# A change to a kernel

A Trainium2 kernel in raw Bass. Each change is traced through the code before it is run; then its result is given, and at the end why.

## The inputs

From the reference program:

~~~python
D_MODEL = 1024
BATCH = 1
SEQ = 512
DEPTH = 2
N_A_LAYERS = DEPTH // 2
N_B_LAYERS = DEPTH - N_A_LAYERS
HEAD_DIM = 64
SB_HEADS = D_MODEL // HEAD_DIM
NSA_HEADS = D_MODEL // HEAD_DIM
NSA_KV_GROUPS = 4
NSA_HPG = NSA_HEADS // NSA_KV_GROUPS
CMP_LEN = 32
CMP_STRIDE = 16
CMP_HIDDEN = 256
SEL_LEN = 64
SEL_TOPK = 16
WINDOW = 512
D_FF = 4 * D_MODEL
ROPE_THETA = 500000.0
ROT_DIM = HEAD_DIM // 4
Q_BLOCK = 128
NORM_EPS = 1e-5
NEG = -1e30
FORCED_SCORE = 1e6
DEPTH_2 = 1
MIX_WIDTH = D_MODEL
SWA_Q_HEADS = 8
SWA_KV_HEADS = 2
SWA_GROUP = SWA_Q_HEADS // SWA_KV_HEADS
WINDOW_2 = 128
BLOCK = 128
DIFF_HEADS = 4
DIFF_VDIM = 2 * HEAD_DIM
SWA_Q_COLS = SWA_Q_HEADS * HEAD_DIM
SWA_KV_COLS = SWA_KV_HEADS * HEAD_DIM
DIFF_QK_COLS = DIFF_HEADS * 2 * HEAD_DIM
DIFF_V_COLS = DIFF_HEADS * DIFF_VDIM
IN_COLS = SWA_Q_COLS + 2 * SWA_KV_COLS + 2 * DIFF_QK_COLS + DIFF_V_COLS
SWA_OUT = SWA_Q_HEADS * HEAD_DIM
DIFF_OUT = DIFF_HEADS * DIFF_VDIM
MEM_LEN = 256
CROSS_HEADS = 4
def setup_inputs(seed=0):
    out = dict(first_inputs(seed))
    for name, value in second_inputs(seed + 1).items():
        if name != "x":
            out[name + "_2"] = value
    return out
def setup_inputs(seed=0):
    import zlib
    import numpy as np
    out = dict(_drawn_inputs(seed))
    spreads = {}
    factors = {'kv_norm': 8.0,
     'nsa_gate_b': 4.53,
     'g_mix_2': 4.641,
     'sinks_2': 8.0,
     'lambda_q1_2': 6.379,
     'lambda_k1_2': 4.569,
     'lambda_k2_2': 4.039,
     'g_diff_2': 5.433,
     'g_cross_2': 8.0,
     'g_mem_2': 8.0,
     'g_mlp_2': 10.011,
     'g_final_2': 8.33}
    for name, (base, spread) in spreads.items():
        noise = np.random.default_rng([zlib.crc32(name.encode()), seed]).standard_normal(out[name].shape)
        drawn = base * np.exp(spread * noise) if base else spread * noise
        out[name] = __import__('jax').numpy.asarray(drawn.astype(out[name].dtype))
    for name, factor in factors.items():
        out[name] = (out[name] * factor).astype(out[name].dtype)
    return out
~~~

## The kernel

This version passes the check below. Parts that the changes do not touch are left out, as marked.

~~~python
import concourse.bass as bass
from concourse import mybir
from concourse.alu_op_type import AluOpType as ALU
from contextlib import ExitStack
import numpy as np
F32 = mybir.dt.float32
F32R = mybir.dt.float32r
I32 = mybir.dt.int32
ACT = mybir.ActivationFunctionType
AXL = mybir.AxisListType
P = 128
S = 512
D = 1024
KT = D // P
QT = S // P
MEM = 256
HD = 64
BLK = 256
CH = 4
NCMP = 31
# ... lines 21 to 23 left out
BIG = 3e38
# ... lines 25 to 35 left out
NBLK = 0
# ... lines 37 to 40 left out
def build_program(nc, dram, out):
    b = FIRST
    with ExitStack() as ctx:
        base = [(nc.sbuf_base + 63) // 64 * 64]
        def place(name, shape, dt=F32, at=None):
            size = 4 * int(np.prod(shape[1:]))
            size = (size + 31) // 32 * 32
            if at is None:
                at = base[0]
                base[0] += size
            return nc.alloc_sbuf_tensor_at(name, shape, dt, offset=at)
        def sem(name):
            return ctx.enter_context(nc.semaphore(name))
        KB = 1024
        x = place("x_res", [P, KT, S])
        HOFF = base[0]
        h_hi = place("h_hi", [P, KT, S], F32R)
        h_lo = place("h_lo", [P, KT, S], F32R)
        w_raw = place("w_raw", [P, 2, KT, BLK])
        w_hi = place("w_hi", [P, 2, KT, BLK], F32R)
        w_lo = place("w_lo", [P, 2, KT, BLK], F32R)
        OOFF = base[0]
        o_hi = place("o_hi", [P, KT, S], F32R)
        o_lo = place("o_lo", [P, KT, S], F32R)
        AOFF = base[0]
        base[0] += 48 * KB
        NOFF = base[0]
        nrm = place("nrm", [P, 2, S])
        rstd = place("rstd", [P, S])
        XOFF = base[0]
# ... lines 71 to 99 left out
        rcol = place("rcol", [P, QT])
        gain12 = place("gain12", [P, KT])
        hid_buf = place("hid_buf", [P, 2, S], at=NOFF)
        lamw = place("lamw", [P, 4, HD], at=AOFF + 32 * KB)
        lams = place("lams", [P, 8], at=AOFF + 34 * KB)
        lamp = place("lamp", [P, HD], at=AOFF + 35 * KB)
        assert base[0] <= nc.sbuf_usable_end, (base[0], nc.sbuf_usable_end)
        sb_qk = place("sb_qk", [P, 24, S], at=AOFF)
        left = place("left", [P, 3, 2, 5 * P], at=HOFF)
        leftT = place("leftT", [P, 2, 2, 5 * P], at=HOFF + 15 * KB)
        v_steps = place("v_steps", [P, 2, QT, P], at=HOFF + 25 * KB)
# ... lines 111 to 116 stand in the diff
        k_slc = place("k_slc", [P, 4, S], at=AOFF + 32 * KB)
        k_win = place("k_win", [P, 4, S], at=AOFF + 40 * KB)
        q_plain = place("q_plain", [P, KT, S], at=AOFF)
        q_rot = place("q_rot", [P, KT, S], at=AOFF + 16 * KB)
        n_probs = place("n_probs", [P, 4, 2, 5 * P], at=HOFF)
        n_probsT = place("n_probsT", [P, 2, 2, 5 * P], at=HOFF + 20 * KB)
        cmpT = place("cmpT", [P, 2, S], at=NOFF + KB)
        cstat = place("cstat", [P, 4, 16], at=NOFF)
        cpre, cwork, cexpb = (place("c" + n, [P, 2 * BLK], at=OOFF + 2 * i * KB) for i, n in enumerate(("pre", "work", "expb")))
        cact = place("cact", [P, 2, 4 * NCMP], at=OOFF + 6 * KB)
        cval = place("cval", [P, 2, 4, 4, NCP], at=OOFF + 16 * KB)
        gates_T = place("gates_T", [P, S], at=OOFF + 24 * KB)
        rope_t = place("rope_t", [P, 2, S], at=NOFF)
        angle = place("angle", [P, 2, S], at=OOFF + 8 * KB)
# ... lines 131 to 150 left out
        x_probsT = place("x_probsT", [P, 2, 2, S], at=AOFF + 40 * KB)
        macc = place("macc", [P, MEM], at=AOFF)
        msq = place("msq", [P, MEM], at=AOFF + 2 * KB)
        mrstd = place("mrstd", [P, MEM], at=AOFF + KB)
        ps = ctx.enter_context(nc.psum_tensor("ps", [P, 8, S], F32))
        flat = ps[:, :, :].rearrange("p a b -> p (a b)")
        raw_landed = [sem("raw_landed0"), sem("raw_landed1")]
        hi_ready, split_ready = sem("hi_ready"), sem("split_ready")
        tile_done, tile_free = sem("tile_done"), sem("tile_free")
        x_landed = [sem("x_landed%d" % i) for i in range(4)]
        first_landed, const_landed, mem_landed, pos_landed = sem("first_landed"), sem("const_landed"), sem("mem_landed"), sem("pos_landed")
        out_stored, shifted, dup_k, dup_a = sem("out_stored"), sem("shifted"), sem("dup_k"), sem("dup_a")
        sq_ready, acc_ready, sum_done = sem("sq_ready"), sem("acc_ready"), sem("sum_done")
        std_ready, rstd_ready, rhi_ready, r_ready = sem("std_ready"), sem("rstd_ready"), sem("rhi_ready"), sem("r_ready")
# ... lines 165 to 171 stand in the diff
            "s", "mx", "nm", "p", "rc", "pn", "t", "c0", "c1", "pv", "ohi", "olo"))
        n_s, n_mx, n_nm, n_p, n_rc, n_pn, n_pv, n_ohi, n_olo = (sem("n_" + n) for n in (
            "s", "mx", "nm", "p", "rc", "pn", "pv", "ohi", "olo"))
        n_t, n_c0, n_c1 = sem("n_t"), sem("n_c0"), sem("n_c1")
        b_added, b_hi, b_split, half_ready, cgel, cexp, ccmp, ccmp_done = (sem("c_" + n) for n in (
            "add", "bhi", "bsplit", "half", "gel", "exp", "cmp", "done"))
        cturned = sem("c_turned")
        rope_mm, rope_a, rope_b, rope_ready = sem("rope_mm"), sem("rope_a"), sem("rope_b"), sem("rope_ready")
        gsum, gexp, g_ready, lam_s, lam_e, consts_ready = sem("gsum"), sem("gexp"), sem("g_ready"), sem("lam_s"), sem("lam_e"), sem("consts_ready")
        trig_v, trig_a = sem("trig_v"), sem("trig_a")
        r_swapped, r_parts, r_turned = sem("r_swapped"), sem("r_parts"), sem("r_turned")
        f_s, f_mx, f_low, f_bias, f_snk, f_p, f_den, f_rc, f_scaled, f_a, f_t, f_c0, f_c1, f_pv, f_hi, f_lo = (sem("f_" + n) for n in (
            "s", "mx", "low", "bias", "snk", "p", "den", "rc", "scaled", "a", "t", "c0", "c1", "pv", "hi", "lo"))
        d_od, d_squared, d_summed, d_std, d_rstd, d_scaled, d_turned, d_hi, d_lo = (sem("d_" + n) for n in (
            "od", "squared", "summed", "std", "rstd", "scaled", "turned", "hi", "lo"))
        def wait(eng, s, value):
            if not isinstance(value, int) or value > 0:
                eng.wait_ge(s, value)
        def f32(ap):
            return ap.bitcast(F32)
# ... lines 192 to 198 left out
        NORMS = dict(
            mix0=norm(None, [x_split(g_of("mix0"))], [(x, S, None, acc)], "T"),
            mlp0=norm(b["sb_o"], [x_split(g_of("mlp0"))], [(x, S, None, acc)], "T"),
            kv=norm(b["kv"] - 4, [x_split(g_of("kv"))], [(x, S, None, acc)], "TN"),
            mlp1=norm(b["nsa_o"], [x_split(g_of("mlp1"))], [(x, S, None, acc)], "T"),
            mix2=norm(b["in"] - 4, [x_split(gain12)], [(x, S, None, acc), (x, S, g_of("final1"), acc2)], "double"),
            mem=norm(None, [], [], "memory"),
            cross=norm(b["out"], [x_split(g_of("cross"))], [(x, S, None, acc)], "T"),
            mlp2=norm(b["co"], [x_split(g_of("mlp2"))], [(x, S, None, acc)], "T"),
            final2=norm(NBLK - 4, [], [(x, S, None, acc)], "T"))
        counts = [0, 0, 0]
        for i, k in enumerate(NORMS.values()):
            k.update(i=i, h0=counts[0], s0=counts[1], a0=counts[2])
            counts[0] += KT * len(k["splits"])
# ... lines 213 to 222 stand in the diff
                act.activation(hi[:, t, 0:n], src[:, t, :], ACT.Copy, scale=g[:, t:t + 1]).then_inc(hhi_ready, 1)
            m = len(k["squares"])
            for p, (src, n, g, into) in enumerate(k["squares"] if squares else []):
                if t > 0:
                    wait(act, acc_ready, k["a0"] + m * (t - 1) + p)
                act.activation((into if t == 0 else sq)[:, 0:n], src[:, t, :], ACT.Square,
                               scale=1.0 if g is None else g[:, t:t + 1]).then_inc(sq_ready, 1)
        def vector_tile(dve, name, t, squares=True, splits=True):
            k = NORMS[name]
            m = len(k["splits"])
            for p, (src, n, g, hi, lo) in enumerate(k["splits"] if splits else []):
                dve.wait_ge(hhi_ready, k["h0"] + m * t + p + 1)
                dve.scalar_tensor_tensor(out=lo[:, t, 0:n], in0=src[:, t, :], scalar=g[:, t:t + 1], in1=f32(hi[:, t, 0:n]),
                                         op0=ALU.mult, op1=ALU.subtract).then_inc(h_ready, 1)
            m = len(k["squares"])
            for p, (src, n, g, into) in enumerate(k["squares"] if squares else []):
                dve.wait_ge(sq_ready, k["s0"] + m * t + p + 1)
                if t > 0:
                    wait(dve, acc_ready, k["a0"] + m * (t - 1) + p)
                    dve.tensor_tensor(into[:, 0:n], into[:, 0:n], sq[:, 0:n], ALU.add).then_inc(acc_ready, 1)
            if k["parts"] == "double" and t == KT - 1:
                dve.wait_ge(acc_ready, k["a1"] - 1)
                dve.scalar_tensor_tensor(out=acc2, in0=acc, scalar=EPS, in1=acc2, op0=ALU.mult, op1=ALU.add).then_inc(acc_ready, 1)
        def scalar_memory(act, first, n):
            for t in range(first, first + n):
                act.wait_ge(mem_landed, 16)
                act.activation(m_hi[:, t, :], mem[:, t, :], ACT.Copy, scale=g_of("mem")[:, t:t + 1]).then_inc(mem_hi, 1)
                wait(act, mem_added, t - 1)
                act.activation((macc if t == 0 else msq)[:, :], mem[:, t, :], ACT.Square).then_inc(mem_squared, 1)
        def vector_memory(dve, first, n):
            for t in range(first, first + n):
                dve.wait_ge(mem_hi, t + 1)
                dve.scalar_tensor_tensor(out=m_lo[:, t, :], in0=mem[:, t, :], scalar=g_of("mem")[:, t:t + 1], in1=f32(m_hi[:, t, :]),
                                         op0=ALU.mult, op1=ALU.subtract).then_inc(mem_split, 1)
                dve.wait_ge(mem_squared, t + 1)
                if t > 0:
                    wait(dve, mem_added, t - 1)
                    dve.tensor_tensor(macc[:, :], macc[:, :], msq[:, :], ALU.add).then_inc(mem_added, 1)
        MEMORY_TILES = {0: (0, 2), 1: (2, 3), 2: (5, 3)}
        def tensor_root(pe, name):
            k = NORMS[name]
            wait(pe, std_ready, k["i"])
            if k["parts"] == "memory":
                pe.wait_ge(mem_added, KT - 1)
                columns, tokens = macc, 2
            else:
                pe.wait_ge(acc_ready, k["a1"])
                mm = pe.matmul(ps[:, 4, :], ones[:, :], acc, start=True, stop=True)
                columns, tokens = acc, QT
# ... lines 272 to 280 left out
        def scalar_root(act, name):
            k = NORMS[name]
            if name == "mix0":
                for t in range(KT):
                    scalar_tile(act, name, t, splits=False)
            act.wait_ge(sum_done, k["i"] + 1)
            root = lambda dst, src, e=0: act.activation(dst, src, ACT.Sqrt, bias=eps_c[:, e:e + 1], scale=1.0 / D)
            if k["parts"] == "double":
                root(sq, ps[:, 4, :])
                root(rcol[:, :], ps[:, 6, 0:QT], 1)
                root(rstd[:, :], ps[:, 5, :], 1).then_inc(std_ready, 1)
                return
            if k["parts"] == "memory":
                root(mrstd[:, :], ps[:, 5, 0:MEM])
                root(rcol[:, 0:2], ps[:, 6, 0:2]).then_inc(std_ready, 1)
                return
            if k["parts"] == "TN":
                root(rcol[:, :], ps[:, 6, 0:QT])
            root(rstd[:, :], ps[:, 4, :]).then_inc(std_ready, 1)
        def vector_root(dve, name):
            k = NORMS[name]
            if name == "mix0":
                for t in range(KT):
                    vector_tile(dve, name, t, splits=False)
            dve.wait_ge(std_ready, k["i"] + 1)
            if k["parts"] != "T":
                n = 2 if k["parts"] == "memory" else QT
                dve.reciprocal(rcol[:, 0:n], rcol[:, 0:n])
            r = mrstd if k["parts"] == "memory" else rstd
            dve.reciprocal(r[:, :], r[:, :]).then_inc(rstd_ready, 1)
            dve.wait_ge(rstd_ready, k["i"] + 1)
# ... lines 312 to 318 left out
        def vector_place(dve, name, root, first=0, n=KT):
# ... lines 320 to 331 left out
        def block_steps(eng, n, step, ahead=0):
# ... lines 333 to 343 left out
        def scalar_split(act, blk, par, half):
            act.wait_ge(raw_landed[par], 16 * half + 16)
            wait(act, tile_done, 2 * blk - 2)
            act.activation(w_hi[:, par, :, :], w_raw[:, par, :, :], ACT.Copy).then_inc(hi_ready, 1)
        def vector_split(dve, blk, par):
            dve.wait_ge(hi_ready, blk + 1)
            dve.tensor_tensor(w_lo[:, par, :, :], w_raw[:, par, :, :], f32(w_hi[:, par, :, :]), ALU.subtract).then_inc(split_ready, 1)
# ... lines 351 to 358 left out
        def three(pe, o, l_hi, l_lo, r_hi, r_lo, first, last):
            pe.matmul(o, l_hi, r_hi, start=first, stop=False)
            pe.matmul(o, l_hi, r_lo, start=False, stop=False)
            return pe.matmul(o, l_lo, r_hi, start=False, stop=last)
        def tensor_block_T(pe, blk, par, r_hi, r_lo, n, ready=None, tiles=(0, 1), root=None, order=tuple(range(KT)), last=None, inner=None):
            pe.wait_ge(split_ready, blk + 1)
            for j in tiles:
                if inner is not None and j == 1:
                    inner(pe)
                pe.wait_ge(tile_free, 2 * blk + j + 1)
                for k in order:
                    if last is not None and j == 0 and k in last:
                        last[k]()
                    if ready is not None and j == 0:
                        wait(pe, *(ready(k) if callable(ready) else (ready[0], ready[1] + ready[2] * k + 1)))
                    w = slice(j * P, j * P + P)
                    mm = three(pe, ps[:, 2 * par + j, 0:n], w_hi[:, par, k, w], w_lo[:, par, k, w],
                               r_hi[:, k, 0:n], r_lo[:, k, 0:n], k == order[0], k == order[-1])
                mm.then_inc(tile_done, 1)
                if root is not None and j == (NORMS[root]["parts"] == "double"):
                    tensor_root(pe, root)
        def tensor_block_N(pe, blk, par, plan):
            a_hi, a_lo = (m_hi, m_lo) if plan is MEMORY else (h_hi, h_lo)
            pe.wait_ge(split_ready, blk + 1)
            for j, parts in plan:
                pe.wait_ge(tile_free, 2 * blk + j + 1)
# ... lines 385 to 389 left out
                mm.then_inc(tile_done, 1)
# ... lines 391 to 393 left out
        def ready(name, split=0):
            return (h_ready, NORMS[name]["h0"] + split, len(NORMS[name]["splits"]))
# ... lines 396 to 398 left out
        def tensor_linear_T(pe, first, n, r_hi, r_lo, tokens=S, ready=None, root=None, between=None, order=tuple(range(KT)), last=None):
            def step(i, u):
                head = isinstance(i, int) and i + u == 0
# ... lines 402 to 406 left out
        def tensor_linear_N(pe, first, n, plan, between=None):
# ... lines 408 to 411 left out
        def scalar_linear(act, first, n, root=None, between=None):
# ... lines 413 to 418 left out
        def vector_linear(dve, first, n, evacuate, root=None, between=None):
            def step(i, u):
# ... lines 421 to 423 left out
                for j in (0, 1):
                    dve.wait_ge(tile_done, 2 * (first + 2 * i + u) + j + 1)
                    evacuate(i, u, j, 2 * ((first + u) % 2) + j).then_inc(tile_free, 1)
# ... lines 427 to 436 left out
        def vector_residual(dve, name):
            first = NORMS[name]["first"]
            for q in range(4):
                next_split(dve, "vector", first, 0, q)
                for j in (0, 1):
                    t = 2 * q + j
                    dve.wait_ge(tile_done, 2 * first + t + 1)
                    dve.tensor_tensor(x[:, t, :], ps[:, 2 * ((first + q) % 2) + j, :], x[:, t, :], ALU.add).then_inc(tile_free, 1)
                    vector_tile(dve, name, t)
                if name == "cross" and q in MEMORY_TILES:
                    vector_memory(dve, *MEMORY_TILES[q])
        def to_T(dve, dst, n=S, root=rstd):
            return lambda i, u, j, bank: dve.tensor_tensor(dst[:, 4 * i + 2 * u + j, 0:n], ps[:, bank, 0:n], root[:, 0:n], ALU.mult)
        def to_N(dve, dst):
            def evacuate(i, u, j, bank):
                return dve.tensor_tensor(dst[:, 2 * j:2 * j + 2, span(BLK * (2 * i + u), BLK)],
# ... lines 453 to 522 stand in the diff
        BLOCKS = (((0, 0), (0, 3), (1, 3), (2, 3), (3, 3)), ((0, 1), (0, 2), (1, 1), (1, 2), (2, 2)))
        def segment(k, i):
            t = TILES[k % 2][i]
            at = P * (TILES[k % 2][0] + 1) if i else 0
            return t, at, P * (t + 1)
        EARLY = 2
        def left_of(k):
            return left_early[:, k, :, :] if k < EARLY else left[:, k % 3, :, :]
        def steps_of(p):
            return v_early if p == 0 else v_steps[:, p % 2, :, :]
        def score_bank(k):
            return 4 if k < EARLY else 0
        def tensor_sb(pe):
# ... lines 536 to 577 left out
            def first_scores(pe):
                pe.wait_ge(tile_free, 4 + 2 * (b["sb_qkv"] + 8))
                pe.wait_ge(k_begun, 1)
                scores(0)
            def rest():
# ... lines 583 to 585 left out
                pe.wait_ge(tile_free, 4 + 2 * b["sb_o"])
# ... lines 587 to 600 left out
        def scalar_sb(act):
            def beta(k):
                wait(act, k_t, k - 2)
                for i in (0, 1):
                    t, at, w = segment(k, i)
                    act.wait_ge(k_s, 2 * k + i + 1)
                    bank = score_bank(k) + 2 * i
                    act.activation(left_of(k)[:, :, at:at + w], ps[:, bank:bank + 2, 0:w], ACT.Sigmoid,
                                   scale=-HD ** -0.5).then_inc(k_left, 1)
            def copy(k):
                act.wait_ge(k_t, k + 1)
                wait(act, k_pv, k - 1)
                ins = act.activation(leftT[:, k % 2, :, :].rearrange("p a b -> p (a b)"), flat[:, 4 * S:4 * S + 10 * P],
                                     ACT.Copy, bias=-1.0)
                p = k // 2 + 1
                if p < PAIRS:
                    j = 2 * (k % 2)
                    ins = act.activation(v_steps[:, p % 2, j:j + 2, :].rearrange("p a b -> p (a b)"),
# ... lines 619 to 639 left out
        def vector_sb(dve):
# ... lines 641 to 645 left out
            def low(k):
# ... lines 647 to 671 left out
        SCORE_BANK, TURN_BANK = 4, 6
        VALUE_BANK = (0, 2, 2, 4)
# ... lines 674 to 719 left out
        def scalar_cross(act):
            def expo(h):
                act.wait_ge(c_nm, h + 1)
                wait(act, c_t, h - 1)
                for t in range(QT):
                    ins = act.activation(x_probs[:, h % 2, t, :], ps[:, SCORE_BANK + t // 2, MEM * (t % 2):MEM * (t % 2) + MEM], ACT.Exp,
                                         scale=MEM ** -0.5, bias=x_bias[:, h, t:t + 1], accum_out=x_sum[:, h, t:t + 1])
# ... lines 727 to 731 left out
            def high(h):
                act.wait_ge(c_pv, h + 1)
                for mt in range(2):
                    ins = act.activation(o_hi[:, 2 * h + mt, :], ps[:, VALUE_BANK[h] + mt, :], ACT.Copy)
# ... lines 736 to 750 left out
        def vector_cross(dve):
# ... lines 752 to 764 left out
            def low(h):
                dve.wait_ge(c_ohi, h + 1)
                for mt in range(2):
                    t = 2 * h + mt
                    ins = dve.tensor_tensor(o_lo[:, t, :], ps[:, VALUE_BANK[h] + mt, :], f32(o_hi[:, t, :]), ALU.subtract)
# ... lines 770 to 790 left out
        def pool_cross(pool):
            for h in range(HEADS):
                pool.wait_ge(c_rc, h + 1)
                for t in range(QT):
                    ins = pool.tensor_scalar(x_probs[:, h % 2, t, :], x_probs[:, h % 2, t, :], x_rcp[:, h, t:t + 1], None, ALU.mult)
                ins.then_inc(c_pn, 1)
        ND, NF = 8, 16
        def bank(n, i, e):
# ... lines 799 to 817 left out
        def tensor_mixed(pe):
            def scores(n):
                if n == ND:
                    pe.wait_ge(dup_a, 64)
                for i in (0, 1):
                    t, at, k0, w = part(n, i)
# ... lines 824 to 899 left out
        def scalar_mixed(act):
            def expo(n):
# ... lines 902 to 907 left out
                for i in (0, 1):
                    t, at, k0, w = part(n, i)
                    for e in (0, 1):
                        ins = act.activation(f_probs[:, n % 4, e, at:at + w], f_probs[:, n % 4, e, at:at + w], ACT.Exp, scale=-1.0,
# ... lines 912 to 942 left out
        def vector_mixed(dve):
            def largest(n):
                wait(dve, f_t, n - 3)
                for i in (0, 1):
                    t, at, k0, w = part(n, i)
# ... lines 948 to 950 left out
                    for e in (0, 1):
                        ins = dve.tensor_tensor_reduce(f_probs[:, n % 4, e, at:at + w], ps[:, bank(n, i, e), off:off + w], mask, -HD ** -0.5, BIG,
# ... lines 953 to 985 left out
            def output(n):
                if n % 2 == 0:
                    return
                if n < ND:
                    h = n // 2
                    dve.wait_ge(f_pv, n + 1)
                    dve.tensor_copy(od[:, h, :], ps[:, 6 + h % 2, :]).then_inc(d_od, 1)
                    if h == 3:
                        dve.wait_ge(d_od, 4)
                        for t in range(QT):
                            tile = od[:, h, P * t:P * t + P]
                            ins = dve.tensor_tensor_reduce(d_sq[:, P * t:P * t + P], tile, tile, 1.0, 0.0, ALU.mult, ALU.add,
                                                           d_sum[:, h, t:t + 1])
                        ins.then_inc(d_summed, 1)
                    return
                p = n // 2 - 4
                dve.wait_ge(f_hi, p + 1)
                dve.tensor_tensor(o_lo[:, p, :], ps[:, 6 + p % 2, :], f32(o_hi[:, p, :]), ALU.subtract).then_inc(f_lo, 1)
            def sums(h):
                dve.wait_ge(d_squared, h + 1)
                dve.tensor_reduce(d_sum[:, h, :], d_sq[:, :].rearrange("p (a b) -> p a b", a=QT), AXL.X,
                                  ALU.add).then_inc(d_summed, 1)
# ... lines 1008 to 1058 left out
        NSA = []
# ... lines 1060 to 1271 left out
        def scalar_swap(act, first, n):
            for k in range(first, first + n):
                act.wait_ge(tile_free, 4 + 2 * b["in"] + k + 1)
                wait(act, r_turned, k - 3)
                for to, at, sign in HALVES:
                    ins = act.activation(swapped[to:to + 32, k % 4, :], inp[at:at + 32, k, :], ACT.Copy, scale=sign)
# ... lines 1278 to 1286 left out
        def tensor_compress(pe):
            for c in range(2):
                for half in range(2):
                    blk = b["cmp"] + 2 * c + half
# ... lines 1291 to 1349 left out
        def vector_rows(c):
            def low(dve):
# ... lines 1352 to 1389 left out
        def vector_turned(dve):
# ... lines 1391 to 1393 left out
            for m in range(2):
                four = ps[:, 6, TC * (2 + m):TC * (3 + m)].rearrange("p (g n) -> p g n", g=4).unsqueeze(2).broadcast_to([P, 4, 4, NCMP])
                ins = dve.tensor_copy(cval[:, m, :, :, 0:NCMP], four)
# ... lines 1397 to 1452 left out
        def vector_gates(dve):
            gb = gate_b[:, :].unsqueeze(1).broadcast_to([P, QT, 48])
            blk = b["gate"]
# ... lines 1456 to 1509 left out
        def _(pe):
# ... lines 1511 to 1513 left out
            for q, behind, inner in ((8, None, None), (9, first_values, None), (10, first_scores, None), (11, None, second_scores)):
                blk = b["sb_qkv"] + q
# ... lines 1516 to 1537 left out
            gate, par = b["gate"], b["gate"] % 2
# ... lines 1539 to 1552 left out
            blk = b["in"] + 6
# ... lines 1554 to 1613 left out
        def _(dve):
            for _ in range(4):
                dve.engine_nop().then_inc(tile_free, 1)
# ... lines 1617 to 1627 left out
            for q in range(4):
                blk = b["sb_qkv"] + 8 + q
                next_split(dve, "vector", b["sb_qkv"] + 8, 0, q)
                for j in (0, 1):
                    if q == 3:
                        scan(j)
                    dve.wait_ge(tile_done, 2 * blk + j + 1)
                    value_tile(q // 2, q % 2, j, 2 * (blk % 2) + j).then_inc(tile_free, 1)
# ... lines 1636 to 1677 left out
            vector_linear(dve, b["ckv"], 4, to_T(dve, c_k, MEM, mrstd), root="mem",
                          between={1: lambda dve: vector_root(dve, "cross")})
            def memory_v(i, u, j, bank):
                return dve.tensor_scalar(c_v[:, j, span(BLK * (2 * i + u), BLK)], ps[:, bank, 0:BLK], rcol[:, j:j + 1], None, ALU.mult)
            vector_linear(dve, b["ckv"] + 4, 4, memory_v)
            vector_linear(dve, b["cq"], 4, to_T(dve, c_q), between=vector_cross(dve))
            vector_residual(dve, "mlp2")
            vector_mlp(dve, 2, "mlp2", "final2")
            vector_root(dve, "final2")
            vector_place(dve, "final2", rstd[:, :])
def weight_blocks(w):
# ... lines 1689 to 1698 stand in the diff
    m = np.zeros((P, P), np.float32)
    for p in range(P):
        d = p % period
        if d < half:
            m[p + half, p] = -1.0
        elif d < 2 * half:
            m[p - half, p] = 1.0
    return m
def constants():
    f = np.float32
    q, k = np.arange(P)[:, None], np.arange(P)[None, :]
# ... lines 1710 to 1772 left out
~~~

## The check

Each version is built for the chip and then run in the instruction-level simulator with its race detector on. The run must end, and the outputs must be finite and agree with the reference within bounds. A version can fail by a data race, a semaphore race, a deadlock, NaN or inf, wrong values, a read of memory that it has not written, or a refusal by the build. The simulator fills memory that was never written with NaN and refuses most reads of bytes that still belong to an earlier tile.

## Change 1, to the kernel above

~~~diff
--- before.py
+++ after.py
@@ -111,6 +111,13 @@
         v_tile = place("v_tile", [P, 2, S], at=NOFF)
         left_early = place("left_early", [P, 2, 2, 5 * P], at=OOFF + 16 * KB)
         v_early = place("v_early", [P, QT, P], at=OOFF + 26 * KB)
+        tok_raw = place("tok_raw", [P, 4, 4, BLK], at=AOFF)
+        tok_lo = place("tok_lo", [P, 4, 4, BLK], F32R, at=AOFF)
+        tok_hi = place("tok_hi", [P, 4, 4, BLK], F32R, at=AOFF + 16 * KB)
+        sum_raw = place("sum_raw", [P, 4, 4, P], at=AOFF + 32 * KB)
+        sum_lo = place("sum_lo", [P, 4, 4, P], F32R, at=AOFF + 32 * KB)
+        sum_hi = place("sum_hi", [P, 4, 4, P], F32R, at=AOFF + 40 * KB)
+        first_product = place("first_product", [P, BLK], at=XOFF)
         e_cmp = place("e_cmp", [P, 2, 4, S], at=AOFF)
         kv_nat = place("kv_nat", [P, 8, S], at=AOFF + 16 * KB)
         b_raw = place("b_raw", [P, 16, 4, NCMP], at=AOFF + 40 * KB)
@@ -165,7 +172,11 @@
         mem_hi, mem_split, mem_squared, mem_added, final1_ready = (sem(n) for n in (
             "mem_hi", "mem_split", "mem_squared", "mem_added", "final1_ready"))
         hhi_ready, h_ready, xn_ready = sem("hhi_ready"), sem("h_ready"), sem("xn_ready")
-        hid_y, hid_hi, hid_ready = sem("hid_y"), sem("hid_hi"), sem("hid_ready")
+        hid_y, hid_hi, hid_ready, hid_scaled = sem("hid_y"), sem("hid_hi"), sem("hid_ready"), sem("hid_scaled")
+        tok_made, tok_gained, tok_high, tok_ready = sem("tok_made"), sem("tok_gained"), sem("tok_high"), sem("tok_ready")
+        sums_made, sums_high, plain_high, plain_ready = sem("sums_made"), sem("sums_high"), sem("plain_high"), sem("plain_ready")
+        product_done, product_copied, product_added = sem("product_done"), sem("product_copied"), sem("product_added")
+        late_done, late_free = sem("late_done"), sem("late_free")
         k_mask, k_s, k_left, k_scan, k_v, k_first, k_begun, k_t, k_c, k_pv, k_hi, k_lo = (sem("k_" + n) for n in (
             "mask", "s", "left", "scan", "v", "first", "begun", "t", "c", "pv", "hi", "lo"))
         c_s, c_mx, c_nm, c_p, c_rc, c_pn, c_t, c_c0, c_c1, c_pv, c_ohi, c_olo = (sem("x_" + n) for n in (
@@ -213,10 +224,12 @@
             counts[1] += KT * len(k["squares"])
             counts[2] += max(0, KT - 1) * len(k["squares"]) + (k["parts"] == "double")
             k["a1"] = counts[2]
-        def scalar_tile(act, name, t, squares=True, splits=True):
+        def scalar_tile(act, name, t, squares=True, splits=True, final=None):
             k = NORMS[name]
             if name == "mix0":
                 act.wait_ge(x_landed[t // 2], 16)
+            elif final is not None:
+                act.wait_ge(*final)
             else:
                 act.wait_ge(tile_free, 4 + 2 * k["first"] + t + 1)
             for src, n, g, hi, lo in k["splits"] if splits else []:
@@ -453,70 +466,255 @@
                                          ps[:, bank, :].rearrange("p (a b) -> p a b", a=2),
                                          rcol[:, 2 * j:2 * j + 2].unsqueeze(2).broadcast_to([P, 2, BLK]), ALU.mult)
             return evacuate
-        def chunk_steps(eng, body):
-            body(0)
-            with eng.Fori(1, CH - 1) as c:
-                body(c)
-            body(CH - 1)
+        SLOTS = 32
+        PLAIN = 3
+        SEVENS = 16 - PLAIN
+        HIDDEN = {slot: slot for slot in range(PLAIN)}
+        HIDDEN.update({PLAIN + 1 + 2 * n: PLAIN + n for n in range(SEVENS)})
+        OUTPUT = {slot: v for v, slot in enumerate(slot for slot in range(SLOTS) if slot not in HIDDEN)}
+        LATE = 14
+        def seven(slot):
+            return slot in HIDDEN and HIDDEN[slot] >= PLAIN
+        def extra_bank(slot):
+            return 4 + 2 * (slot % 2)
+        def quarter(j, half, w):
+            return w[:, 4 * half:4 * half + 4, P * j:P * j + P]
+        def output_bank(blk, slot, i):
+            return 2 * (blk % 2) + i if i < 2 else extra_bank(slot) + i - 2
         def tensor_mlp(pe, m, name):
             first = b["mlp%d" % m]
-            def body(c):
-                start = isinstance(c, int) and c == 0
-                for q in range(4):
-                    head = start and q == 0
-                    tensor_block_T(pe, first + 8 * c + q, (first + q) % 2, h_hi, h_lo, S, ready(name) if head else None,
+            def product(bank, half, left, right):
+                at = BLK * half
+                for k in range(4):
+                    mm = three(pe, ps[:, bank, at:at + BLK], left[0][:, k, :], left[1][:, k, :], right[0][:, k, :], right[1][:, k, :],
+                               k == 0, k == 3)
+                return mm
+            def seven_products(slot):
+                blk = first + slot
+                par = blk % 2
+                n = SEVENS * m + HIDDEN[slot] - PLAIN
+                weights = lambda j, half: (quarter(j, half, w_hi[:, par, :, :]), quarter(j, half, w_lo[:, par, :, :]))
+                tokens = lambda half, side: (h_hi[:, 4 * half:4 * half + 4, BLK * side:BLK * side + BLK],
+                                             h_lo[:, 4 * half:4 * half + 4, BLK * side:BLK * side + BLK])
+                sums = lambda i: (sum_hi[:, i, :, :], sum_lo[:, i, :, :])
+                mixed = lambda i: (tok_hi[:, i, :, :], tok_lo[:, i, :, :])
+                low, c = 2 * par, extra_bank(slot)
+                pe.wait_ge(plain_ready, n + 1)
+                pe.wait_ge(tile_free, 2 * blk + 2)
+                product(c, 0, weights(0, 0), tokens(0, 0)).then_inc(product_done, 1)
+                product(low, 0, weights(0, 1), tokens(1, 0))
+                pe.wait_ge(tok_ready, 2 * m + 2)
+                product(low + 1, 1, weights(1, 1), mixed(3))
+                pe.wait_ge(split_ready, blk + 1)
+                product(c, 1, sums(0), mixed(0))
+                product(c + 1, 0, sums(1), mixed(1))
+                product(low, 1, sums(2), mixed(2))
+                product(low + 1, 0, sums(3), tokens(1, 1)).then_inc(tile_done, 2)
+            def output(slot):
+                blk, v = first + slot, OUTPUT[slot]
+                par, c = blk % 2, v // 2
+                w = lambda side, k, i: side[:, par, :, :].rearrange("p a b -> p (a b)")[:, S * k + P * i:S * k + P * i + P]
+                if v % 2 == 0:
+                    pe.wait_ge(hid_ready, 16 * m + 2 * c + 2)
+                pe.wait_ge(split_ready, blk + 1)
+                for i in range(4):
+                    if i % 2 == 0:
+                        pe.wait_ge(tile_free, 2 * blk + i // 2 + 1)
+                    for k in range(4):
+                        o = 4 * (c % 2) + k
+                        mm = three(pe, ps[:, output_bank(blk, slot, i), :], w(w_hi, k, i), w(w_lo, k, i), o_hi[:, o, :], o_lo[:, o, :],
+                                   k == 0, k == 3)
+                    if i % 2:
+                        mm.then_inc(tile_done, 1)
+                    elif v >= LATE:
+                        mm.then_inc(late_done, 1)
+            for slot in range(SLOTS):
+                if slot in OUTPUT:
+                    output(slot)
+                elif seven(slot):
+                    seven_products(slot)
+                else:
+                    head = slot == 0
+                    tensor_block_T(pe, first + slot, (first + slot) % 2, h_hi, h_lo, S, ready(name) if head else None,
                                    root=name if head else None)
-                for q in range(4, 8):
-                    tensor_block_T(pe, first + 8 * c + q, (first + q) % 2, o_hi, o_lo, S,
-                                   (hid_ready, 8 * (CH * m + c), 1) if q == 4 else None)
-            chunk_steps(pe, body)
         def scalar_mlp(act, m, name, following):
             first = b["mlp%d" % m]
-            def body(c):
-                for q in range(8):
-                    blk = first + 8 * c + q
-                    if not (isinstance(c, int) and blk + 1 >= NBLK):
-                        scalar_split(act, blk + 1, (first + q + 1) % 2, (first + q + 1) // 2 + 4 * c)
-                    if isinstance(c, int) and c + q == 0:
-                        scalar_root(act, name)
-                    for j in (0, 1):
-                        t = 2 * q + j
-                        n = 8 * (CH * m + c) + t
-                        if q < 4:
-                            act.wait_ge(tile_free, 2 * blk + j + 5)
-                            act.activation(hid_buf[:, t % 2, :], hid_buf[:, t % 2, :], ACT.Square).then_inc(hid_y, 1)
-                            act.wait_ge(hid_y, n + 1)
-                            act.activation(o_hi[:, t, :], hid_buf[:, t % 2, :], ACT.Copy).then_inc(hid_hi, 1)
-                        elif isinstance(c, int) and c == CH - 1:
-                            scalar_tile(act, following, t - 8)
-            chunk_steps(act, body)
+            def hidden(slot):
+                w, blk = HIDDEN[slot], first + slot
+                n = 16 * m + w
+                if seven(slot):
+                    act.wait_ge(hid_scaled, SEVENS * m + w - PLAIN + 1)
+                else:
+                    act.wait_ge(tile_free, 4 + 2 * blk + 2)
+                act.activation(hid_buf[:, :, :], hid_buf[:, :, :], ACT.Square).then_inc(hid_y, 1)
+                act.wait_ge(hid_y, n + 1)
+                t = 2 * w % 8
+                act.activation(o_hi[:, t:t + 2, :], hid_buf[:, :, :], ACT.Copy).then_inc(hid_hi, 1)
+            def plain_quarters(slot):
+                blk = first + slot
+                par = blk % 2
+                act.wait_ge(raw_landed[par], 16 * (blk // 2) + 16)
+                act.wait_ge(tile_done, 2 * blk - 2)
+                act.activation(w_hi[:, par, 4:8, :], w_raw[:, par, 4:8, :], ACT.Copy).then_inc(plain_high, 1)
+                act.activation(quarter(0, 0, w_hi[:, par, :, :]), quarter(0, 0, w_raw[:, par, :, :]), ACT.Copy).then_inc(plain_high, 1)
+            def sums(slot):
+                n = SEVENS * m + HIDDEN[slot] - PLAIN
+                act.wait_ge(sums_made, 4 * n + 3)
+                act.activation(sum_hi[:, 0:3, :, :], sum_raw[:, 0:3, :, :], ACT.Copy).then_inc(sums_high, 1)
+                act.wait_ge(sums_made, 4 * n + 4)
+                act.activation(sum_hi[:, 3, :, :], sum_raw[:, 3, :, :], ACT.Copy).then_inc(hi_ready, 1)
+            def copy_product(slot):
+                n = SEVENS * m + HIDDEN[slot] - PLAIN
+                act.wait_ge(product_done, n + 1)
+                act.activation(first_product[:, :], ps[:, extra_bank(slot), 0:BLK], ACT.Copy).then_inc(product_copied, 1)
+            def gained():
+                g = NORMS[name]["splits"][0][2]
+                act.wait_ge(tok_made, 4 * m + 1)
+                for k in range(4):
+                    ins = act.activation(tok_raw[:, 0, k, :], tok_raw[:, 0, k, :], ACT.Copy, scale=g[:, k:k + 1])
+                ins.then_inc(tok_gained, 1)
+            def tokens_high():
+                act.wait_ge(tok_made, 4 * m + 4)
+                for i in (0, 2):
+                    act.activation(tok_hi[:, i:i + 2, :, :], tok_raw[:, i:i + 2, :, :], ACT.Copy).then_inc(tok_high, 1)
+            for slot in range(SLOTS):
+                blk = first + slot
+                if seven(slot + 1):
+                    plain_quarters(slot + 1)
+                elif blk + 1 < NBLK:
+                    scalar_split(act, blk + 1, (blk + 1) % 2, (blk + 1) // 2)
+                if slot == 0:
+                    scalar_root(act, name)
+                if slot - 1 in HIDDEN:
+                    hidden(slot - 1)
+                if seven(slot + 1):
+                    sums(slot + 1)
+                if seven(slot):
+                    copy_product(slot)
+                if slot == 1:
+                    gained()
+                if slot == 2:
+                    tokens_high()
+                if OUTPUT.get(slot, 0) >= LATE:
+                    for i in range(4):
+                        final = (tile_free, 4 + 2 * blk + i // 2 + 1) if i % 2 else (
+                            late_free, 4 * m + 2 * (OUTPUT[slot] - LATE) + i // 2 + 1)
+                        scalar_tile(act, following, 4 * (OUTPUT[slot] % 2) + i, final=final)
         def vector_mlp(dve, m, name, following):
             first = b["mlp%d" % m]
-            def body(c):
-                for q in range(8):
-                    blk = first + 8 * c + q
-                    if not (isinstance(c, int) and blk + 1 >= NBLK):
-                        vector_split(dve, blk + 1, (first + q + 1) % 2)
-                    if isinstance(c, int) and c + q == 0:
-                        vector_root(dve, name)
-                    for j in (0, 1):
-                        bank = ps[:, 2 * ((first + q) % 2) + j, :]
-                        dve.wait_ge(tile_done, 2 * blk + j + 1)
-                        if q >= 4:
-                            t = 2 * (q - 4) + j
-                            dve.tensor_tensor(x[:, t, :], bank, x[:, t, :], ALU.add).then_inc(tile_free, 1)
-                            if isinstance(c, int) and c == CH - 1:
-                                vector_tile(dve, following, t)
-                            continue
-                        t = 2 * q + j
-                        n = 8 * (CH * m + c) + t
-                        if not (isinstance(c, int) and c == 0 and t < 2):
-                            dve.wait_ge(hid_ready, n - 1)
-                        dve.scalar_tensor_tensor(out=hid_buf[:, t % 2, :], in0=bank, scalar=0.0, in1=rstd[:, :],
-                                                 op0=ALU.max, op1=ALU.mult).then_inc(tile_free, 1)
-                        dve.wait_ge(hid_hi, n + 1)
-                        dve.tensor_tensor(o_lo[:, t, :], hid_buf[:, t % 2, :], f32(o_hi[:, t, :]), ALU.subtract).then_inc(hid_ready, 1)
-            chunk_steps(dve, body)
+            def sums_and_lows(slot):
+                blk = first + slot
+                par = blk % 2
+                n = SEVENS * m + HIDDEN[slot] - PLAIN
+                raw, hi, lo = (w[:, par, :, :] for w in (w_raw, w_hi, w_lo))
+                dve.wait_ge(raw_landed[par], 16 * (blk // 2) + 16)
+                dve.wait_ge(tile_done, 2 * blk - 2)
+                dve.tensor_tensor(sum_raw[:, 0, :, :], quarter(1, 0, raw), quarter(1, 1, raw), ALU.add).then_inc(sums_made, 1)
+                dve.tensor_tensor(sum_raw[:, 1, :, :], quarter(1, 0, raw), quarter(0, 0, raw), ALU.subtract).then_inc(sums_made, 1)
+                dve.wait_ge(sums_made, 4 * n + 1)
+                dve.tensor_tensor(sum_raw[:, 2, :, :], sum_raw[:, 0, :, :], quarter(0, 0, raw), ALU.subtract).then_inc(sums_made, 1)
+                dve.wait_ge(plain_high, 2 * n + 1)
+                dve.tensor_tensor(lo[:, 4:8, :], raw[:, 4:8, :], f32(hi[:, 4:8, :]), ALU.subtract)
+                dve.wait_ge(plain_high, 2 * n + 2)
+                dve.tensor_tensor(quarter(0, 0, lo), quarter(0, 0, raw), f32(quarter(0, 0, hi)), ALU.subtract).then_inc(plain_ready, 1)
+                dve.wait_ge(sums_made, 4 * n + 3)
+                dve.tensor_tensor(sum_raw[:, 3, :, :], quarter(0, 1, raw), sum_raw[:, 2, :, :], ALU.subtract).then_inc(sums_made, 1)
+                dve.wait_ge(sums_high, n + 1)
+                dve.wait_ge(sums_made, 4 * n + 4)
+                dve.tensor_tensor(sum_lo[:, 0:3, :, :], sum_raw[:, 0:3, :, :], f32(sum_hi[:, 0:3, :, :]), ALU.subtract)
+                dve.wait_ge(hi_ready, blk + 1)
+                dve.tensor_tensor(sum_lo[:, 3, :, :], sum_raw[:, 3, :, :], f32(sum_hi[:, 3, :, :]), ALU.subtract).then_inc(split_ready, 1)
+            def add_products(slot):
+                blk = first + slot
+                n = SEVENS * m + HIDDEN[slot] - PLAIN
+                low, c = 2 * (blk % 2), extra_bank(slot)
+                q = hid_buf[:, :, :].rearrange("p a (b c) -> p (a b) c", b=2)
+                two = lambda bank: ps[:, bank, :].rearrange("p (a b) -> p a b", a=2)
+                twice = lambda ap: ap.unsqueeze(1).broadcast_to([P, 2, BLK])
+                dve.wait_ge(hid_ready, 16 * m + HIDDEN[slot])
+                dve.wait_ge(product_copied, n + 1)
+                dve.wait_ge(tile_done, 2 * blk + 2)
+                dve.tensor_tensor(q[:, 0:2, :], two(low), twice(first_product[:, :]), ALU.add).then_inc(product_added, 1)
+                dve.wait_ge(product_added, 3 * n + 1)
+                dve.tensor_tensor(q[:, 2, :], ps[:, c + 1, 0:BLK], q[:, 1, :], ALU.add).then_inc(product_added, 1)
+                dve.wait_ge(product_added, 3 * n + 2)
+                dve.tensor_tensor(q[:, 1:4:2, :], twice(ps[:, c, BLK:2 * BLK]), q[:, 1:3, :], ALU.add).then_inc(product_added, 1)
+                dve.wait_ge(product_added, 3 * n + 3)
+                dve.tensor_tensor(q[:, 1:3, :], two(low + 1), q[:, 1:3, :], ALU.add).then_inc(tile_free, 2)
+                dve.wait_ge(tile_free, 4 + 2 * blk + 2)
+                dve.scalar_tensor_tensor(out=hid_buf[:, :, :], in0=hid_buf[:, :, :], scalar=0.0,
+                                         in1=rstd[:, :].unsqueeze(1).broadcast_to([P, 2, S]),
+                                         op0=ALU.max, op1=ALU.mult).then_inc(hid_scaled, 1)
+            def plain_hidden(slot):
+                blk = first + slot
+                wait(dve, hid_ready, 16 * m + HIDDEN[slot])
+                for j in (0, 1):
+                    dve.wait_ge(tile_done, 2 * blk + j + 1)
+                    dve.scalar_tensor_tensor(out=hid_buf[:, j, :], in0=ps[:, 2 * (blk % 2) + j, :], scalar=0.0, in1=rstd[:, :],
+                                             op0=ALU.max, op1=ALU.mult).then_inc(tile_free, 1)
+            def hidden_low(slot):
+                w = HIDDEN[slot]
+                t = 2 * w % 8
+                dve.wait_ge(hid_hi, 16 * m + w + 1)
+                dve.tensor_tensor(o_lo[:, t:t + 2, :], hid_buf[:, :, :], f32(o_hi[:, t:t + 2, :]), ALU.subtract).then_inc(hid_ready, 1)
+            def output(slot):
+                blk, v = first + slot, OUTPUT[slot]
+                for i in (0, 2):
+                    t, bank = 4 * (v % 2) + i, output_bank(blk, slot, i)
+                    dve.wait_ge(tile_done, 2 * blk + i // 2 + 1)
+                    dve.tensor_tensor(x[:, t:t + 2, :], ps[:, bank:bank + 2, :], x[:, t:t + 2, :], ALU.add).then_inc(tile_free, 1)
+            def late_output(slot):
+                blk, v = first + slot, OUTPUT[slot]
+                for i in range(4):
+                    t, bank = 4 * (v % 2) + i, output_bank(blk, slot, i)
+                    if i % 2:
+                        dve.wait_ge(tile_done, 2 * blk + i // 2 + 1)
+                    else:
+                        dve.wait_ge(late_done, 4 * m + 2 * (v - LATE) + i // 2 + 1)
+                    dve.tensor_tensor(x[:, t, :], ps[:, bank, :], x[:, t, :], ALU.add).then_inc(tile_free if i % 2 else late_free, 1)
+                    vector_tile(dve, following, t)
+            g = NORMS[name]["splits"][0][2]
+            x_part = lambda k, side: x[:, k, BLK * side:BLK * side + BLK]
+            def token_difference():
+                dve.wait_ge(acc_ready, NORMS[name]["a1"])
+                dve.tensor_tensor(tok_raw[:, 0, :, :], x[:, 0:4, BLK:2 * BLK], x[:, 0:4, 0:BLK], ALU.subtract).then_inc(tok_made, 1)
+            def token_sums():
+                dve.wait_ge(tok_gained, m + 1)
+                for i, (k0, side, take) in ((2, (4, 1, 0)), (1, (0, 0, 2)), (3, (4, 0, 2))):
+                    if i == 1:
+                        dve.wait_ge(tok_made, 4 * m + 2)
+                    for k in range(4):
+                        ins = dve.scalar_tensor_tensor(out=tok_raw[:, i, k, :], in0=x_part(k0 + k, side), scalar=g[:, k0 + k:k0 + k + 1],
+                                                       in1=tok_raw[:, take, k, :], op0=ALU.mult, op1=ALU.subtract)
+                    ins.then_inc(tok_made, 1)
+            def tokens_low():
+                for n, i in enumerate((0, 2)):
+                    dve.wait_ge(tok_high, 2 * m + n + 1)
+                    dve.tensor_tensor(tok_lo[:, i:i + 2, :, :], tok_raw[:, i:i + 2, :, :], f32(tok_hi[:, i:i + 2, :, :]),
+                                      ALU.subtract).then_inc(tok_ready, 1)
+            for slot in range(SLOTS):
+                blk = first + slot
+                if seven(slot + 1):
+                    sums_and_lows(slot + 1)
+                elif blk + 1 < NBLK:
+                    vector_split(dve, blk + 1, (blk + 1) % 2)
+                if slot == 0:
+                    vector_root(dve, name)
+                    token_difference()
+                if slot == 1:
+                    token_sums()
+                if slot == 2:
+                    tokens_low()
+                if slot - 1 in HIDDEN:
+                    hidden_low(slot - 1)
+                if seven(slot):
+                    add_products(slot)
+                elif slot in HIDDEN:
+                    plain_hidden(slot)
+                elif OUTPUT[slot] < LATE:
+                    output(slot)
+                else:
+                    late_output(slot)
         PAIRS = 8
         STEPS = 2 * PAIRS
         TILES = ((3, 0), (2, 1))
@@ -1689,10 +1887,13 @@
     n = w.shape[1] // BLK
     return [np.ascontiguousarray(w[:, BLK * i:BLK * (i + 1)].reshape(KT, P, BLK).transpose(1, 0, 2)) for i in range(n)]
 def mlp_blocks(w1, w2):
-    out = []
-    for c in range(CH):
-        out += weight_blocks(w1[:, D * c:D * (c + 1)]) + weight_blocks(w2[D * c:D * (c + 1), :])
-    return out
+    hidden = weight_blocks(w1)
+    output = [np.ascontiguousarray(w2[S * c:S * c + S, S * half:S * half + S].reshape(4, P, S).transpose(1, 0, 2)).reshape(P, KT, BLK)
+              for c in range(8) for half in (0, 1)]
+    out = hidden[:3]
+    for n in range(13):
+        out += [output[n], hidden[3 + n]]
+    return out + output[13:]
 def features(a):
     return np.ascontiguousarray(a.T.reshape(-1, P, a.shape[0]).transpose(1, 0, 2))
 def rotation(period, half):
~~~

### Trace

1. The diff, hunk by hunk.
 - Placement: `tok_raw`/`tok_lo` at AOFF, `tok_hi` at AOFF+16K, `sum_raw`/`sum_lo` at AOFF+32K, `sum_hi` at AOFF+40K, `first_product` (1 KiB) at XOFF.
 - Semaphores: 14 more.
 - `scalar_tile`: gains `final`, an alternative wait.
 - MLP bodies: 32 unrolled slots. Hidden blocks sit in slots 0,1,2 (plain) and 4,6..28 (seven products). Outputs sit in 3,5..27,29,30,31. Banks are `2*(blk%2)+i` plus 4/5 on even slots and 6/7 on odd slots.
 - `mlp_blocks`: new host order.

2. Space. tok is 4·4·256·4 = 16 KiB twice, sum is 8 KiB twice, together 48 KiB, exactly the AOFF region. `base` does not grow. What lies at XOFF is in left-out lines, so its aliasing stays open.

3. Block order. Host: hidden 0,1,2, then (output n, hidden 3+n) for n=0..12, then outputs 13,14,15, which is 32 blocks. Kernel: slot 3 is v=0, slot 4 is w=3, slot 27 is v=12, slot 28 is w=15, then v=13,14,15. They match. The output block is [P,4,512] flattened, and the read `S*k+P*i` picks row tile k and column tile i. Hidden w goes to tiles `2*w%8`, and output uses `4*(c%2)+k` with c=v//2, i.e. w=2c, 2c+1. This closes.

4. Are the seven products right? With A the weights transposed and B the tokens, sums are S1=A21+A22, A21−A11, S2=S1−A11 and S4=A12−S2. Tokens are T1=B12−B11, tok2=B22−T1, tok1=B11−tok2=B12−B22 and tok3=B21−tok2. Then q0=P2+P1; q1=S2·T2+P1=U2; q2=U2+(A21−A11)(B12−B22)=U3. The write `q[:, 1:4:2]` gives q1=U2+P5 and q3=U3+P5. The last add gives q1+S4·B22 and q2+A22·tok3. These are the Winograd results with right signs. Scaling by `rstd` comes after recombination and is per token, so mixing tokens first is linear and harmless. The gain is applied once to T1 (`gained`) and through `scalar=g` to the others.

5. In-place token splits. `tok_made` runs 4m+1 (difference), +2 (i=2), +3, +4; i=1 waits 4m+2 before reading tok 2. ACT's high copies wait 4m+4; DVE overwrites each pair only after its `tok_high`. PE waits `tok_ready` 2m+2. Closed.

6. Weight sums. For n=0 (slot 4), made in iteration 3, both engines wait `tile_done` 2blk−2, the end of slot 2. For slot 6 that is the end of slot 4, the previous reader of sum and w buffers. sum 2 waits 4n+1, sum 3 waits 4n+3, the lows wait `sums_high` and 4n+4, the last waits `hi_ready` blk+1. The increments of `hi_ready` and `split_ready` stay one per block. P1, P2 and A22·tok3 read quarters (0,0), (0,1) and (1,1), all covered by `plain_ready`.

7. PSUM reuse by output slots. `tile_free` at 2blk+1 frees two banks only if the slot two earlier was an output or seven. Slot 3 follows plain slot 1, whose first increment covers only bank 2par. Does i=1 of slot 3 overwrite the second bank early? v=0 first waits `hid_ready` 16m+2, issued by `hidden_low(1)` after both reads of slot 1. Closed. Slot 4 waits 2blk+2. Slots 30 and 31 follow a seven and a normal output.

8. Root bank 4: ACT reads it before `std_ready`, and slot 3 depends on hidden values scaled by that `rstd`. The next root waits `a1`, after every late tile has been read. Closed.

9. Hidden ring. w at slot 2w−2 overwrites tiles of w−4, last read by output v≤w−3 in slot at most 2w−3. ACT waits `hid_scaled`, hence `tile_done` of slot 2w−2, and TensorE completes matmuls in program order. For w=15, slot 28 comes after slot 27. `hid_buf` is refilled only after `hid_ready` 16m+w. `first_product` is refilled only after `product_done` of the next seven, which PE issues after `tile_free` of the former one.

10. Deadlock. Iteration 1: ACT does split(2), hidden(0), `gained`; DVE does split(2), `token_sums`, hidden_low(0), plain_hidden(1). hidden(0) needs `tile_free` from plain_hidden(0), in iteration 0. Iteration 2: ACT hidden(1) precedes `tokens_high`, fed by iteration 1. Iteration 3: DVE's `sums_and_lows(4)` waits `sums_high`, behind ACT hidden(2), which needs plain_hidden(2) of iteration 2. Iteration 5: ACT hidden(4) needs add_products(4) of iteration 4. Iteration 28: `product_copied` comes from ACT after split of 29, whose `tile_done` is slot 27. Iteration 30: output v=14 waits `hid_ready` 16m+16, from iteration 29. No cycle.

11. Late slots. `late_done` and `late_free` carry i=0 and 2 (4 per m), while `tile_done` and `tile_free` carry i=1 and 3. Totals per block remain 2. ACT's `final` values equal those, with t=0..3 in slot 30 and 4..7 in slot 31. `h_hi` is last read in slot 28, before slot 30 finishes. Closed.

12. Bank c inside a seven slot. PE writes P1 to columns 0..255 of bank c and increments `product_done`; ACT then reads these in `copy_product`. PE later writes P5 to columns 256..511 of the same bank. Is the read ordered before it? PE waits between only on `tok_ready` and `split_ready` blk+1, and the latter is made in DVE's iteration slot−1, before ACT's copy. Nothing orders the two. The bytes are disjoint and P5's start flag clears bits, not data, so values survive in the absence of a collision. The Trainium skill's PSUM page says two engines at once on one bank and quadrant collide, even at disjoint columns.
 Do they meet in time? ACT performs one 2048-element split (about 1.9 µs), then a 256-column copy. PE has P1, P2 and A22·tok3 before P5, three groups of 12 matmuls of 256 columns, roughly 1.3 µs each if they stream one column per cycle. P5 starts near 3.9 µs, the copy ends near 2.4 µs. They miss each other normally, unless `raw_landed` for the next block is late. It remains a real exposure.

13. Operand rules. Each new DVE instruction has at most one PSUM input, and all start at partition 0. Other same-bank halves are read after `tile_done`. Groups sharing a bank run one after another, so a later start flag hurts no open group.

14. Weighing. Arithmetic, order, counts and reuse close. The riskiest access is ACT's read of `ps[:, extra_bank(slot), 0:BLK]` against P5 in the same bank: disjoint bytes, separated by time rather than a wait. A bank-wide ordering check would report it as a data race; a check by bytes or by actual overlap would not. No line closes it outright; the separating line is `product(low + 1, 1, ...)` standing before P5. The forecast leans to a pass, with that race as the main alternative.

Verdict before the run: it passes the check (chance of passing: 62 in 100).

### Result

The version failed with a data race.

~~~text
PsumBankConflict: PSUM bank conflict (core 0): PE WRITE(ps) and the earlier Activation READ(ps) both use PSUM bank 4, partitions 0-31, and nothing orders them: the earlier instruction is Activation instruction #147 and engine PE is only synchronized with Activation instructions through #145.
Prior Instruction I-12729 : ACT Activation wait:S[product_done]>=1 out=[dt.float32@first_product_112_set:[[256, 128], [1, 256]]] in=[dt.float32@ps_set+2048:[[4096, 128], [1, 256]], 0, 1, 0] func=ActivationFunctionType.Copy  update:S[product_copied]++1
Current Instruction I-2078 :  PE Matmult wait:S[split_ready]>=21 out=[dt.float32@ps_set+2304:[[4096, 128], [1, 256]]] in=[dt.float32r@tok_hi_108_set:[[4096, 128], [1, 256]], dt.float32r@sum_hi_111_set:[[2048, 128], [1, 128]]] start_tensor_calc=True stop_tensor_calc=False tile_size=(128, 128) tile_position=(0, 0) 
~~~

## Trying a fix

Step 12 found it: in slot 4, the copy waiting `product_done` >= 1 reads bank 4 from offset 2048; the matmul waiting `split_ready` >= 21 writes at 2304. `product(c, 1, sums(0), mixed(0))` must wait for `product_copied`; no other printed reuse shows this slip.

~~~diff
--- before.py
+++ after.py
@@ -507,4 +507,5 @@
                 product(low + 1, 1, weights(1, 1), mixed(3))
                 pe.wait_ge(split_ready, blk + 1)
+                pe.wait_ge(product_copied, n + 1)
                 product(c, 1, sums(0), mixed(0))
                 product(c + 1, 0, sums(1), mixed(1))
~~~

Copy n increments `product_copied` to n + 1, so the new wait puts P5 after its read of the bank. The copy needs only `product_done`, issued earlier by the same PE body, and the next block's split, whose `tile_done` count belongs to the previous slot. No cycle or changed count appears. The remaining risk is a later fault hidden by this stop, for instance memory shared at `XOFF` in left-out lines. Chance of passing: 80 in 100.

The patched version passed the check.

The run bears out the missing wait: with `pe.wait_ge(product_copied, n + 1)` before P5, the conflict is gone and no other fault appeared; the patched version was not run on a chip. The patch cures the fault with no change to the products or the slots. It gives up the overlap of P5, and of what follows it on PE, with the copy. The forecast's risk at `XOFF` was a guess at left-out lines, and the run showed no fault there.

## Why change 1 failed

The deciding rule is order by bank and quadrant. The Trainium skill's PSUM page states it for a chip: two engines on one bank and quadrant at once collide, with wrong reads and status 1004. Harm needs overlap in time. Before the change, ACT read no product bank in these bodies: DVE read each whole bank after `tile_done`, and PE refilled it after `tile_free`.

The trace in hindsight. Step 12 found the exact pair and said "Nothing orders the two", but steps 12 and 14 then let estimated time stand in for a wait: "separated by time rather than a wait", and a "separating line" named in `product(low + 1, 1, ...)`. A product on the same PE queue orders nothing on ACT. The wait on `product_copied` that the patched version adds is what was missing.

The estimate also starts both engines together, though no wait holds the three products before P5 until ACT begins that iteration, so "They miss each other normally" does not follow. In ACT's iteration of a seven slot the copy sits behind the next block's `scalar_split`, which waits on `raw_landed`. Step 12 names that wait as the exception, and it leaves the copy's time without a fixed bound.

To carry over. When a change lets two engines read or write one PSUM bank in the same quadrant, as here where ACT reads one half and TensorE still has a product to write to the other, look for semaphore waits that order the two accesses; disjoint columns and estimated times do not order them.
